# A change to a kernel

A Trainium2 kernel in Tile. Each change is traced through the code before it is run; then its result is given, and at the end why.

## The inputs

From the reference program:

~~~python
D_MODEL = 2048
BATCH = 1
SEQ = 512
DEPTH = 1
GRID_W = 64
R_HEADS = 16
R_HEAD_DIM = 64
R_WIDTH = R_HEADS * R_HEAD_DIM
DECAY_LORA = 64
ICLR_LORA = 64
A_Q_HEADS = 16
A_KV_HEADS = 4
A_HEAD_DIM = 64
A_GROUP = A_Q_HEADS // A_KV_HEADS
A_WIDTH = A_Q_HEADS * A_HEAD_DIM
A_KV_WIDTH = A_KV_HEADS * A_HEAD_DIM
AXIS_DIM = A_HEAD_DIM // 2
Q_BLOCK = 128
ROPE_THETA = 10000.0
N_BRANCHES = 2
NORM_EPS = 1e-6
GN_EPS = 64e-5
SHIFT_SIZES = (R_WIDTH, R_WIDTH, R_WIDTH, 2 * DECAY_LORA, 2 * ICLR_LORA)
SHIFT_WIDTH = 3 * R_WIDTH + 2 * DECAY_LORA + 2 * ICLR_LORA
REST_SIZES = (R_WIDTH, A_WIDTH, A_KV_WIDTH, A_KV_WIDTH, A_WIDTH, N_BRANCHES * D_MODEL)
D_IN = SHIFT_WIDTH + 2 * R_WIDTH // 2 * 1 + 2 * A_WIDTH + 2 * A_KV_WIDTH + N_BRANCHES * D_MODEL - R_WIDTH + R_WIDTH // 1 * 0
kernel_name = "hybrid_rwkv7_axial_gqa_gated_block"
_first_inputs = setup_inputs
_narrow_inputs = setup_inputs
~~~

The reference program's inputs, by name, type and shape:

~~~text
x: float32 [1, 512, 2048]
norm_g: float32 [1, 2048]
w_in: float32 [1, 2048, 11008]
shift_mu: float32 [1, 2, 3328]
w0: float32 [1, 2, 1024]
w_up: float32 [1, 2, 64, 1024]
a0: float32 [1, 2, 1024]
a_up: float32 [1, 2, 64, 1024]
k_k: float32 [1, 1024]
k_a: float32 [1, 1024]
r_k: float32 [1, 1024]
gn_w: float32 [1, 1024]
gn_b: float32 [1, 1024]
q_norm_g: float32 [1, 64]
k_norm_g: float32 [1, 64]
w_branch_rwkv: float32 [1, 1024, 2048]
w_branch_attn: float32 [1, 1024, 2048]
w_out: float32 [1, 2048, 2048]
final_norm_g: float32 [2048]
~~~

## The kernel

This version passes the check below.

~~~python
from contextlib import ExitStack, nullcontext
import numpy as np
import concourse.bass as bass
import concourse.tile as tile
from concourse import mybir
F32 = mybir.dt.float32
F32R = mybir.dt.float32r
AF = mybir.ActivationFunctionType
ALU = mybir.AluOpType
AX = mybir.AxisListType
PSUM = bass.MemoryType.PSUM
DRAM = bass.MemoryType.DRAM
T = 512
D = 2048
NKT = 16
C = 64
NC = T // C
NT = 8
NSTRIP = 86
HS = float(np.exp(-0.5))
NORM_EPS = 1e-6
GN_EPS = 64e-5
S_R, S_K, S_V, S_WD, S_AD, S_Z, S_Q, S_KA, S_VA, S_ZA, S_GR, S_GA = 0, 8, 16, 24, 25, 26, 34, 42, 44, 46, 54, 70
P_NG, P_MU0, P_MU1, P_W0, P_A0, P_KK, P_KA, P_RK, P_GW, P_GB, P_QG, P_KG = 0, 16, 42, 68, 84, 100, 108, 116, 124, 132, 140, 141
NPAR = 142
def constants():
    ident = np.eye(128, dtype=np.float32)
    s = np.arange(128)[:, None] % C
    t = np.arange(C)[None, :]
    mk = np.zeros((128, 2, 2, 2, C), np.float32)
    for d in range(2):
        strict = (t > s) if d == 0 else (t < s)
        incl = (t >= s) if d == 0 else (t <= s)
        mk[:, d, 0, 0], mk[:, d, 0, 1] = strict, incl
        mk[:, d, 1, 0], mk[:, d, 1, 1] = incl, strict
    reset = np.ones((128, T), np.float32)
    reset[:, ::C] = 0.0
    half = np.arange(128)[:, None] // C
    hs = (half == np.arange(2)[None, :]).astype(np.float32)
    blk = (half == np.arange(128)[None, :] // C).astype(np.float32)
    j = np.arange(32)[None, :]
    low = (np.arange(128)[:, None] % 32 > j).astype(np.float32)
    one = (np.arange(128)[:, None] % 32 == j).astype(np.float32)
    small = np.concatenate([ident, mk.reshape(128, 512), reset, hs, blk, low, one], axis=1)
    f32 = np.float32
    rows = T // 64
    row = np.repeat(np.arange(rows, dtype=f32), 64)
    col = np.tile(np.arange(64, dtype=f32), rows)
    freqs = (f32(10000.0) ** (-np.arange(0, 32, 2, dtype=f32) / f32(32))).astype(f32)
    ang = np.concatenate([row[:, None] * freqs, col[:, None] * freqs], axis=-1).astype(f32)
    cos, sin = np.cos(ang).astype(f32).T, np.sin(ang).astype(f32).T
    ch = (np.arange(128) % 64) // 2
    sign = np.where(np.arange(128) % 2 == 0, -1.0, 1.0).astype(f32)[:, None]
    rope = np.concatenate([cos[ch], sin[ch] * sign], axis=1)
    return np.ascontiguousarray(small), np.ascontiguousarray(rope)
K_ID, K_MK, K_RST, K_HS, K_BLK, K_LOW, K_ONE = 0, 128, 640, 1152, 1154, 1282, 1314
NCON = 1346
def layout(inputs):
    a = {n: np.asarray(v) for n, v in inputs.items()}
    cols = lambda v: v.reshape(-1, 128).T
    rep = lambda v: np.concatenate([v, v]).reshape(128, 1)
    mu = a["shift_mu"][0]
    par = np.concatenate([
        cols(a["norm_g"][0]), cols(mu[0]), cols(mu[1]),
        cols(a["w0"][0]), cols(a["a0"][0]),
        cols(a["k_k"][0]), cols(a["k_a"][0]), cols(a["r_k"][0]),
        cols(a["gn_w"][0]), cols(a["gn_b"][0]),
        rep(a["q_norm_g"][0]), rep(a["k_norm_g"][0])], axis=1)
    up = np.concatenate([a["w_up"][0], a["a_up"][0]])
    up = np.concatenate([up, up], axis=1)
    up = up.reshape(4, 128, NT, 128).transpose(2, 1, 0, 3)
    strips = lambda w, n: w.reshape(w.shape[0] // 128, 128, n, 128).transpose(2, 1, 0, 3)
    con, rope = constants()
    out = dict(
        x=a["x"][0], par=par, up=up,
        w_in=strips(a["w_in"][0], NSTRIP),
        wbr=strips(a["w_branch_rwkv"][0], 16),
        wba=strips(a["w_branch_attn"][0], 16),
        wo=a["w_out"][0].reshape(16, 128, 4, 512).transpose(2, 1, 0, 3),
        fg=np.broadcast_to(a["final_norm_g"][None], (128, D)),
        con=con, rope=rope)
    return {n: np.ascontiguousarray(v) for n, v in out.items()}
class Weave:
    UNIT = 650
    def __init__(self, dense):
        self.t = 0
        self.dense = dense
        self.tasks = []
        self.flags = {}
        self.seq = 0
    def flag(self, name, lag=0):
        self.flags[name] = self.t + lag
    def has(self, name):
        return name in self.flags and self.flags[name] <= self.t
    def add(self, prio, gen):
        self.tasks.append([prio, self.seq, self.t, None, gen])
        self.seq += 1
    def run(self, keep=False):
        while self.tasks or (not keep and not self.dense.empty()):
            ready = [k for k in self.tasks if k[2] <= self.t and (k[3] is None or self.has(k[3]))]
            if ready:
                k = min(ready)
                try:
                    cost, wait, need = next(k[4])
                    self.t += cost
                    k[2], k[3] = self.t + wait, need
                except StopIteration:
                    self.tasks.remove(k)
            elif self.dense.step(self):
                self.t += self.UNIT
            else:
                times = [k[2] for k in self.tasks if k[3] is None or k[3] in self.flags]
                times += [self.flags[k[3]] for k in self.tasks if k[3] in self.flags]
                times = [v for v in times if v > self.t]
                assert times, "stuck"
                self.t = min(times)
class Dense:
    AHEAD = 3
    def __init__(self, load, mult):
        self.load, self.mult = load, mult
        self.strips = []
        self.queue = []
        self.pending = None
    def add(self, spec, need=None):
        self.strips.append((need, spec))
    def empty(self):
        return not (self.strips or self.queue or self.pending)
    def _feed(self, weave):
        while len(self.queue) < self.AHEAD:
            if self.pending is None:
                for j, (need, spec) in enumerate(self.strips):
                    if need is None or weave.has(need):
                        del self.strips[j]
                        self.pending = [spec, 0]
                        if "pre" in spec:
                            spec["pre"]()
                        break
                else:
                    return
            spec, q = self.pending
            self.queue.append([spec, q, self.load(spec, q), 0])
            self.pending = [spec, q + 1] if q + 1 < spec["nq"] else None
    def step(self, weave):
        self._feed(weave)
        if not self.queue:
            return False
        part = self.queue[0]
        spec, q, w, j = part
        self.mult(spec, q, w, j)
        part[3] += 1
        if part[3] == 4:
            self.queue.pop(0)
            if q + 1 == spec["nq"]:
                spec["done"](spec["acc"])
                if "flag" in spec:
                    weave.flag(spec["flag"], 3000)
        return True
OPT = dict(manual=True, tls=True, sub="dve")
def context(nc):
    return tile.TileContext(nc, schedule_with_timeline_sim=OPT["tls"])
def emit(nc, tc, A, out, dbg=None):
    with (tc.manual_schedule(engines={mybir.EngineType.PE}) if OPT["manual"] else nullcontext()):
        emit_all(nc, tc, A, out, dbg)
def emit_all(nc, tc, A, out, dbg):
    ve, ac, po, pe, sp = nc.vector, nc.scalar, nc.gpsimd, nc.tensor, nc.sync
    def f(ap):
        return ap.bitcast(F32)
    def tap(name, ap):
        if dbg is not None and name in dbg:
            sp.dma_start(out=dbg[name], in_=ap)
    top = ExitStack()
    cp = top.enter_context(tc.tile_pool(name="cp", bufs=1))
    big = top.enter_context(tc.tile_pool(name="big", bufs=1))
    wp = top.enter_context(tc.tile_pool(name="wp", bufs=2))
    ps = top.enter_context(tc.tile_pool(name="ps", bufs=2, space=PSUM))
    dr = top.enter_context(tc.tile_pool(name="dr", bufs=1, space=DRAM))
    con = cp.tile([128, NCON], F32, name="con")
    par = cp.tile([128, NPAR], F32, name="par")
    ident = con[:, K_ID:K_ID + 128]
    mk = con[:, K_MK:K_MK + 512].rearrange("p (d e t) -> p d e t", d=2, e=2)
    rst = con[:, K_RST:K_RST + T]
    hs2 = con[:, K_HS:K_HS + 2]
    blk = cp.tile([128, 128], F32R, name="blk")
    der = cp.tile([128, 66], F32, name="der")
    mhalf = cp.tile([128, 16], F32, name="mhalf")
    c0 = der[:, 0:26]
    oka = der[:, 26:34]
    wah = der[:, 34:66]
    pc = lambda i: par[:, i:i + 1]
    ch = lambda ap: ap.rearrange("p (c t) -> p c t", t=C)
    lo_, hi_ = slice(0, 64), slice(64, 128)
    def rsqrt(dst, src, n):
        po.tensor_tensor(out=dst, in0=src, in1=mhalf[:, :n], op=ALU.pow)
    def split(dst_hi, dst_lo, src, eng=None):
        ac.copy(dst_hi, src)
        (eng or ve).tensor_tensor(out=dst_lo, in0=src, in1=f(dst_hi), op=ALU.subtract)
    fsp = dr.tile([NSTRIP - S_Z, 128, T], F32, name="fsp")
    osp = dr.tile([NT, 128, T], F32, name="osp")
    tsp = dr.tile([NT, 128, 4, T], F32, name="tsp")
    hh = big.tile([128, NKT, T], F32R, name="hh", tag="hi")
    hl = big.tile([128, NKT, T], F32R, name="hl", tag="lo")
    def load(spec, q):
        raw = wp.tile([128, 4, 128], F32, tag="raw", name="raw", bufs=4)
        sp.dma_start(out=raw, in_=spec["src"][:, q * 4:(q + 1) * 4, :])
        wh = wp.tile([128, 4, 128], F32R, tag="wh", name="wh", bufs=3)
        wl = wp.tile([128, 4, 128], F32R, tag="wl", name="wl", bufs=3)
        split(wh, wl, raw)
        return wh, wl
    def mult(spec, q, w, j):
        kt = q * 4 + j
        if kt == 0:
            spec["acc"] = ps.tile([128, T], F32, tag="acc", name="acc", bufs=2)
        acc, (xh, xl) = spec["acc"], spec["x"]
        last = kt == spec["nq"] * 4 - 1
        pe.matmul(acc, lhsT=w[0][:, j, :], rhs=xh[:, kt, :], start=(kt == 0), stop=False)
        pe.matmul(acc, lhsT=w[0][:, j, :], rhs=xl[:, kt, :], start=False, stop=False)
        pe.matmul(acc, lhsT=w[1][:, j, :], rhs=xh[:, kt, :], start=False, stop=last)
    dense = Dense(load, mult)
    W = Weave(dense)
    def strip(s, done, need=None, flag=None):
        spec = dict(src=A["w_in"][s], nq=4, x=(hh, hl), done=done)
        if flag:
            spec["flag"] = flag
        dense.add(spec, need)
    def shifted(acc, s, dst):
        ac.activation(dst, acc, AF.Copy, scale=c0[:, s:s + 1])
        ve.scalar_tensor_tensor(out=dst[:, 1:T], in0=acc[:, 0:T - 1], scalar=pc(P_MU0 + s), in1=dst[:, 1:T], op0=ALU.mult, op1=ALU.add)
        ve.scalar_tensor_tensor(out=dst[:, 0:T - 1], in0=acc[:, 1:T], scalar=pc(P_MU1 + s), in1=dst[:, 0:T - 1], op0=ALU.mult, op1=ALU.add)
    with tc.tile_pool(name="xp", bufs=1) as xp, tc.tile_pool(name="xps", bufs=3, space=PSUM) as xps:
        xt = []
        for tt in range(4):
            t_ = xp.tile([128, D], F32, name=f"x{tt}")
            sp.dma_start(out=t_, in_=A["x"][tt * 128:(tt + 1) * 128, :])
            xt.append(t_)
            if tt == 0:
                ac.dma_start(out=con, in_=A["con"])
                ac.dma_start(out=par, in_=A["par"])
        po.memset(mhalf, -0.5)
        ac.copy(blk, con[:, K_BLK:K_BLK + 128])
        ve.tensor_tensor(out=c0, in0=par[:, P_MU0:P_MU0 + 26], in1=par[:, P_MU1:P_MU1 + 26], op=ALU.add)
        ve.tensor_scalar(out=c0, in0=c0, scalar1=-1.0, scalar2=1.0, op0=ALU.mult, op1=ALU.add)
        ve.tensor_scalar(out=oka, in0=par[:, P_KA:P_KA + 8], scalar1=-1.0, scalar2=1.0, op0=ALU.mult, op1=ALU.add)
        ve.tensor_scalar(out=wah, in0=par[:, P_W0:P_W0 + 32], scalar1=0.5, scalar2=None, op0=ALU.mult)
        for tt in range(4):
            sq = xp.tile([128, D], F32, name="xsq", tag="xsq", bufs=1)
            ss = xp.tile([128, 2], F32, name=f"ss{tt}")
            ac.activation(sq, xt[tt], AF.Square, accum_out=ss[:, 0:1])
            ve.tensor_scalar(out=ss[:, 0:1], in0=ss[:, 0:1], scalar1=1.0 / D, scalar2=NORM_EPS, op0=ALU.mult, op1=ALU.add)
            rsqrt(ss[:, 1:2], ss[:, 0:1], 1)
            ve.tensor_scalar(out=xt[tt], in0=xt[tt], scalar1=ss[:, 1:2], scalar2=None, op0=ALU.mult)
        for kt in range(NKT):
            pt = xps.tile([128, T], F32, name="xT", tag="xT")
            for tt in range(4):
                pe.transpose(pt[:, tt * 128:(tt + 1) * 128], xt[tt][:, kt * 128:(kt + 1) * 128], ident)
            ac.activation(hh[:, kt, :], pt, AF.Copy, scale=pc(P_NG + kt))
            ve.scalar_tensor_tensor(out=hl[:, kt, :], in0=pt, scalar=pc(P_NG + kt), in1=f(hh[:, kt, :]), op0=ALU.mult, op1=ALU.subtract)
    ra = ExitStack()
    rw = ra.enter_context(tc.tile_pool(name="rw", bufs=1))
    pr_ = ra.enter_context(tc.tile_pool(name="psr", bufs=3, space=PSUM))
    def g_tile(nm):
        return pr_.tile([128, T], F32, tag="g", name=nm, bufs=3)
    def c_tile(nm):
        return pr_.tile([128, T], F32, tag="c", name=nm, bufs=3)
    AL = rw.tile([128, 2, NC, 2, 128], F32, name="AL")
    L2 = rw.tile([128, 2, NC, 2, 128], F32, name="L2")
    XP = rw.tile([128, 2, NC, 128], F32, name="XP")
    LQ = rw.tile([128, NC, 128], F32, name="LQ")
    po.memset(L2, 0.0)
    po.memset(XP, 0.0)
    po.memset(LQ, 0.0)
    L2b = L2.rearrange("p d c e (h t) -> p d c (e h) t", h=2)
    def temp(nm, dt=F32):
        return rw.tile([128, T], dt, name=nm, tag="e", bufs=4)
    st = rw.tile([128, 4, T], F32R, name="st", tag="bko")
    def lowrank_in(base, s):
        def done(acc):
            y = temp("lw")
            shifted(acc, s, y)
            if base == 0:
                ac.activation(y, y, AF.Tanh)
            for d in range(2):
                a0, b0 = (0, 64) if d == 0 else (64, 0)
                ac.copy(st[a0:a0 + 64, base + d], y[a0:a0 + 64])
                ve.tensor_tensor(out=st[b0:b0 + 64, base + d], in0=y[a0:a0 + 64], in1=f(st[a0:a0 + 64, base + d]), op=ALU.subtract)
        return done
    def lowrank():
        yield 0, 0, "ad"
        for i in range(NT):
            ur = rw.tile([128, 4, 128], F32, name="ur", tag="e", bufs=4)
            uh = rw.tile([128, 4, 128], F32R, name="uh", tag="e", bufs=4)
            ul = rw.tile([128, 4, 128], F32R, name="ul", tag="e", bufs=4)
            ac.dma_start(out=ur, in_=A["up"][i])
            split(uh, ul, ur)
            yield 0, 3000, None
            for j in range(4):
                pw = g_tile("pw")
                pe.matmul(pw, lhsT=uh[:, j, :], rhs=st[:, j], start=True, stop=False)
                pe.matmul(pw, lhsT=ul[:, j, :], rhs=st[:, j], start=False, stop=True)
                col = j * 8 + i
                la = temp("la0")
                ac.activation(la, pw, AF.Tanh, scale=0.5, bias=wah[:, col:col + 1])
                ac.dma_start(out=tsp[i, :, j], in_=la)
                yield 432, 600, None
            W.flag(f"low{i}", 3000)
        W.flag("low")
    rkv = {}
    def shift_strip(nm, i, s):
        def done(acc):
            dst = rw.tile([128, T], F32, name=nm, tag=nm)
            rkv[nm, i] = dst
            shifted(acc, s, dst)
        strip(s, done, need=None if i == 0 else f"B{i - 1}", flag=f"{nm}{i}")
    def filler(s):
        def done(acc):
            tg = wp.tile([128, T], F32, tag="tg", name="tg", bufs=2)
            if S_Q <= s < S_ZA:
                ac.copy(tg, acc)
            else:
                ac.activation(tg, acc, AF.Tanh, scale=0.5)
                if s < S_GR:
                    ve.scalar_tensor_tensor(out=tg, in0=tg, scalar=1.0, in1=acc, op0=ALU.add, op1=ALU.mult)
            ac.dma_start(out=fsp[s - S_Z], in_=tg)
        strip(s, done)
    fact = {}
    def stage_a(i):
        for nm in ("k", "r", "v"):
            yield 0, 0, f"{nm}{i}"
        yield 0, 0, f"low{i}"
        if i:
            yield 0, 0, f"B{i - 1}"
        k, r = rkv["k", i], rkv["r", i]
        la = rw.tile([128, 4, T], F32, name="la")
        sp.dma_start(out=la, in_=tsp[i])
        kk = rw.tile([128, T], F32, name="kk")
        sq = temp("sq")
        ac.activation(sq, k, AF.Square, scale=pc(P_KK + i))
        ac.activation(kk, k, AF.Copy, scale=pc(P_KK + i))
        yield 0, 1500, None
        pss = g_tile("pss")
        for tt in range(4):
            pe.matmul(pss[:, 2 * tt:2 * tt + 2], lhsT=sq[:, tt * 128:(tt + 1) * 128], rhs=hs2, start=True, stop=True)
        rs = rw.tile([128, 16], F32, name="rs")
        ve.tensor_scalar(out=rs[:, 0:8], in0=pss[:, 0:8], scalar1=1e-24, scalar2=None, op0=ALU.max)
        rsqrt(rs[:, 8:16], rs[:, 0:8], 8)
        rb = temp("rb").rearrange("p (t h c) -> p t h c", t=4, h=2)
        ve.tensor_copy(rb, rs[:, 8:16].rearrange("p (t h) -> p t h", h=2).unsqueeze(3).to_broadcast([128, 4, 2, C]))
        ve.tensor_scalar(out=la, in0=la, scalar1=0.5, scalar2=0.5, op0=ALU.mult, op1=ALU.add)
        yield 250, 4500, None
        prb = g_tile("prb")
        for tt in range(4):
            pe.transpose(prb[:, tt * 128:(tt + 1) * 128], rb[:, tt].rearrange("p h c -> p (h c)"), ident)
        ve.tensor_tensor(out=kk, in0=kk, in1=prb, op=ALU.mult)
        ks = rw.tile([128, T], F32, name="ks", bufs=2)
        dirs = []
        for d in range(2):
            sg, a = la[:, d], la[:, 2 + d]
            cs = rw.tile([128, T], F32, name=f"cs{d}")
            ve.tensor_tensor_scan(cs, rst, sg, 0.0, ALU.mult, ALU.add)
            if d == 0:
                po.tensor_tensor(out=sg, in0=cs, in1=sg, op=ALU.subtract)
                ci, ce = cs, sg
            else:
                ve.tensor_tensor(out=ch(cs), in0=ch(cs)[:, :, C - 1:C].to_broadcast([128, NC, C]), in1=ch(cs), op=ALU.subtract)
                po.tensor_tensor(out=sg, in0=cs, in1=sg, op=ALU.add)
                ci, ce = sg, cs
            ke = rw.tile([128, T], F32, name=f"ke{d}")
            ve.tensor_scalar(out=ke, in0=a, scalar1=pc(P_KA + i), scalar2=oka[:, i:i + 1], op0=ALU.mult, op1=ALU.add)
            po.tensor_tensor(out=ke, in0=ke, in1=k, op=ALU.mult)
            po.tensor_tensor(out=a, in0=a, in1=kk, op=ALU.mult)
            dirs.append((ci, ce, a, ke))
        po.tensor_tensor(out=ks, in0=dirs[0][3], in1=dirs[1][3], op=ALU.add)
        ve.scalar_tensor_tensor(out=ks, in0=r, scalar=pc(P_RK + i), in1=ks, op0=ALU.mult, op1=ALU.mult)
        fact[i] = (kk, ks, dirs)
        W.flag(f"A{i}", 6000)
        yield 428, 0, None
    def tile_task(i):
        yield 0, 0, f"A{i}"
        yield 0, 0, f"D{i - 1}" if i else "low"
        r, v = rkv["r", i], rkv["v", i]
        kk, ks, dirs = fact[i]
        BK = rw.tile([128, 2, NC, 128], F32, name="BK", tag="bko")
        PC = rw.tile([128, 2, NC], F32, name="PC")
        for d in range(2):
            ci, ce, b, ke = dirs[d]
            e = temp("e1")
            ac.activation(e, ce, AF.Exp, scale=-HS)
            for h0, eo, sl in ((0, 0, 0), (64, 1, 1)):
                ve.scalar_tensor_tensor(out=AL[h0:h0 + 64, d, :, eo, sl * C:(sl + 1) * C], in0=ch(kk)[h0:h0 + 64], scalar=-1.0,
                                        in1=ch(e)[h0:h0 + 64], op0=ALU.mult, op1=ALU.mult)
            e = temp("e2")
            ac.activation(e, ci, AF.Exp, scale=-HS)
            for h0, eo, sl in ((0, 0, 1), (64, 1, 0)):
                po.tensor_tensor(out=AL[h0:h0 + 64, d, :, eo, sl * C:(sl + 1) * C], in0=ch(r)[h0:h0 + 64], in1=ch(e)[h0:h0 + 64], op=ALU.mult)
            po.tensor_scalar(out=PC[:, d, :].unsqueeze(2), in0=ch(e)[:, :, C - 1:C] if d == 0 else ch(e)[:, :, 0:1],
                             scalar1=1.0, scalar2=0.0, op0=ALU.mult, op1=ALU.add)
            e = temp("e3")
            ac.activation(e, ci, AF.Exp, scale=HS)
            for src, s0 in ((b, 0), (ke, 1)):
                for h0 in (0, 64):
                    sl = s0 if h0 == 0 else 1 - s0
                    ve.tensor_tensor(out=BK[h0:h0 + 64, d, :, sl * C:(sl + 1) * C], in0=ch(src)[h0:h0 + 64], in1=ch(e)[h0:h0 + 64], op=ALU.mult)
        ch_, cl_ = temp("ch_", F32R), temp("cl_", F32R)
        split(ch_, cl_, ks, po)
        pv = g_tile("pv")
        for j in range(4):
            pe.transpose(pv[:, j * 128:(j + 1) * 128], v[:, j * 128:(j + 1) * 128], ident)
        VT = rw.tile([128, 4, 128], F32, name="VT")
        ac.copy(VT, pv.rearrange("p (j c) -> p j c", j=4))
        yield 428, 7500, None
        LB = rw.tile([128, 2, NC, C], F32, name="LB", tag="lb")
        for c in range(0, NC, 2):
            two = slice(c, c + 2)
            lr = []
            for eo in range(2):
                h0 = 64 * eo
                p_ = g_tile("lr").rearrange("p (d c t) -> p d c t", d=2, c=2)
                for d in range(2):
                    for j in range(2):
                        pe.matmul(p_[:, d, j, :], lhsT=BK[h0:h0 + 64, d, c + j, :], rhs=AL[h0:h0 + 64, d, c + j, eo, :], start=True, stop=True)
                lr.append(p_)
            m2 = lambda rows, eo, c0_, c1_: mk[rows, :, eo, c0_:c1_].unsqueeze(2).to_broadcast([64, 2, 2, c1_ - c0_])
            ac.copy(LB[lo_, :, two, :], lr[0][lo_, :, :, 0:C])
            ve.tensor_tensor(out=AL[hi_, :, two, 0, :], in0=lr[0][hi_], in1=m2(hi_, 0, 0, 128), op=ALU.mult)
            ve.tensor_tensor(out=L2[lo_, :, two, 0, C:128], in0=lr[0][lo_, :, :, C:128], in1=m2(lo_, 0, C, 128), op=ALU.mult)
            ac.copy(LB[hi_, :, two, :], lr[1][hi_, :, :, C:128])
            ve.tensor_tensor(out=AL[lo_, :, two, 1, :], in0=lr[1][lo_], in1=m2(lo_, 1, 0, 128), op=ALU.mult)
            ve.tensor_tensor(out=L2[hi_, :, two, 1, 0:C], in0=lr[1][hi_, :, :, 0:C], in1=m2(hi_, 1, 0, C), op=ALU.mult)
            yield 1720, 1000, None
        FT = rw.tile([128, 2, NC, 32], F32, name="FT")
        din = dr.tile([64, 32, 32], F32, name="din", bufs=2)
        dout = dr.tile([64, 32, 32], F32, name="dout", bufs=2)
        for q in range(4):
            b0 = (q % 2) * 32
            rows = slice(q * 32, q * 32 + 32)
            ve.transpose(FT[rows, 0], LB[rows, 0, :, b0:b0 + 32])
            ve.tensor_copy(FT[rows, 1], LB[rows, 1, :, b0:b0 + 32])
            sp.dma_start(out=din[q * 16:q * 16 + 16].rearrange("c s t -> s c t"), in_=FT[rows].rearrange("s d c t -> s (d c) t"))
        B = rw.tile([64, 32, 32], F32, name="B")
        sp.dma_start(out=B, in_=din)
        for q in range(4):
            rows = slice(q * 32, q * 32 + 32)
            ob, e0 = 32 - (q % 2) * 32, (q // 2) * 64
            ve.tensor_copy(LQ[rows, :, e0 + ob:e0 + ob + 32], LB[rows, q % 2, :, ob:ob + 32])
        tm = rw.tile([64, 256], F32, name="tm")
        se = ve if OPT["sub"] == "dve" else po
        for s in range(1, 31):
            n = 31 - s
            tv = tm[:, :n * s].rearrange("p (a b) -> p a b", b=s)
            se.tensor_tensor(out=tv, in0=B[:, s + 1:32, s:s + 1].to_broadcast([64, n, s]), in1=B[:, s:s + 1, 0:s].to_broadcast([64, n, s]), op=ALU.mult)
            se.tensor_tensor(out=B[:, s + 1:32, 0:s], in0=B[:, s + 1:32, 0:s], in1=tv, op=ALU.add)
        sp.dma_start(out=dout, in_=B)
        RR = rw.tile([128, 2, 2, NC, 32], F32, name="RR", tag="lb")
        Rs, RT = RR[:, 0], RR[:, 1]
        for q in range(4):
            rows = slice(q * 32, q * 32 + 32)
            sp.dma_start(out=Rs[rows].rearrange("s d c t -> s (d c) t"), in_=dout[q * 16:q * 16 + 16].rearrange("c s t -> s c t"))
        wide = lambda ap: ap.unsqueeze(1).to_broadcast([128, 2 * NC, 32])
        Rf = Rs.rearrange("p d c t -> p (d c) t")
        ve.tensor_tensor(out=Rf, in0=Rf, in1=wide(con[:, K_LOW:K_LOW + 32]), op=ALU.mult)
        ve.tensor_tensor(out=Rf, in0=Rf, in1=wide(con[:, K_ONE:K_ONE + 32]), op=ALU.add)
        ve.transpose(RT.rearrange("p d c t -> p (d c t)"), Rs.rearrange("p d c t -> p (d c t)"))
        XA = rw.tile([128, NC, 32], F32, name="XA")
        XB = rw.tile([128, NC, 32], F32, name="XB")
        X, XT = (Rs, RT), (RT, Rs)
        for q in range(4):
            rows = slice(q * 32, q * 32 + 32)
            ve.tensor_copy(XA[rows], X[q % 2][rows, q % 2])
        for q in range(4):
            rows = slice(q * 32, q * 32 + 32)
            ve.tensor_copy(XB[rows], XT[1 - q % 2][rows, 1 - q % 2])
            for d in range(2):
                ac.copy(XP[rows, d, :, q * 32:(q + 1) * 32], XT[d][rows, d])
        for d in range(2):
            for g in range(2):
                tb = g_tile("tb").rearrange("p (c h t) -> p c h t", c=4, h=2)
                for j in range(4):
                    pe.transpose(tb[:, j].rearrange("p h t -> p (h t)"), BK[:, d, 4 * g + j, :], ident)
                ac.copy(L2b[:, d, 4 * g:4 * g + 4, 0:4:3, :], tb)
                yield 428, 700, None
        pcf = g_tile("pcf")
        pe.matmul(pcf, lhsT=blk, rhs=ch_, start=True, stop=False)
        pe.matmul(pcf, lhsT=blk, rhs=cl_, start=False, stop=True)
        ve.tensor_tensor(out=ks, in0=pcf, in1=v, op=ALU.mult)
        W.flag(f"B{i}")
        yield 432, OPT.get("subwait", 34000), None
        pq = g_tile("pq").rearrange("p (c t) -> p c t", t=32)
        for c in range(NC):
            pe.matmul(pq[:, c, :], lhsT=LQ[:, c, :], rhs=XA[:, c, :], start=True, stop=True)
        for q in range(4):
            rows = slice(q * 32, q * 32 + 32)
            o0 = (q // 2) * 64 + 32 - (q % 2) * 32
            ac.copy(LQ[rows, :, o0:o0 + 32], pq[rows, 0:NC, :])
        yield 450, 1700, None
        px = g_tile("px").rearrange("p (c t) -> p c t", t=32)
        for c in range(NC):
            pe.matmul(px[:, c, :], lhsT=LQ[:, c, :], rhs=XB[:, c, :], start=True, stop=True)
        for q in range(4):
            rows = slice(q * 32, q * 32 + 32)
            o0 = (q // 2) * 64 + 32 - (q % 2) * 32
            ac.copy(XP[rows, q % 2, :, o0:o0 + 32], px[rows, 0:NC, :])
        yield 450, 0, None
        O = rw.tile([128, 2, 2 * NC, C], F32, name="O", tag="bko")
        SV = None
        for n in range(NC):
            cc = (n, NC - 1 - n)
            both = slice(n, 2 * NC - n, 2 * NC - 1 - 2 * n)
            if SV is None:
                SV = rw.tile([128, 2, 2, 2, C], F32, name="SV", bufs=2)
                po.memset(SV[0:64, :, 0, 0, :], 0.0)
                po.memset(SV[64:128, :, 1, 0, :], 0.0)
            for d in range(2):
                rv = (cc[d] % 2) * 64
                for eo, v0 in ((0, 64), (1, 0)):
                    src = VT[rv:rv + 64, cc[d] // 2, eo * C:(eo + 1) * C]
                    po.tensor_scalar(out=SV[v0:v0 + 64, d, eo], in0=src.unsqueeze(1).to_broadcast([64, 2, C]),
                                     scalar1=1.0, scalar2=0.0, op0=ALU.mult, op1=ALU.add)
            pa = c_tile("pa").rearrange("p (d e x) -> p d e x", d=2, e=4)
            for d in range(2):
                for eo in range(2):
                    pe.matmul(pa[:, d, eo, :], lhsT=AL[:, d, cc[d], eo, :], rhs=SV[:, d, eo, 0, :], start=True, stop=True)
            a0s = rw.tile([128, 2, C], F32, name="a0s", bufs=2)
            ac.copy(a0s[0:64], pa[0:64, :, 0, :])
            ac.copy(a0s[64:128], pa[64:128, :, 1, :])
            ac.copy(O[64:128, 0, both, :], pa[64:128, :, 0, :])
            ac.copy(O[0:64, 0, both, :], pa[0:64, :, 1, :])
            sd = rw.tile([128, 2, 2, C], F32, name="sd", bufs=2)
            if n < NC - 1:
                for d in range(2):
                    for eo in range(2):
                        h = slice(64 * eo, 64 * eo + 64)
                        po.tensor_scalar(out=sd[h, d, eo, :], in0=SV[h, d, eo, 0, :], scalar1=PC[h, d, cc[d]:cc[d] + 1], scalar2=0.0, op0=ALU.mult, op1=ALU.add)
            yield 450, 500, None
            pu = c_tile("pu").rearrange("p (d x) -> p d x", d=8)
            for d in range(2):
                pe.matmul(pu[:, d, :], lhsT=XP[:, d, cc[d], :], rhs=a0s[:, d, :], start=True, stop=True)
            ac.copy(SV[0:64, :, 0, 1, :], pu[0:64, 0:2, :])
            ac.copy(SV[64:128, :, 1, 1, :], pu[64:128, 0:2, :])
            yield 225, 500, None
            px2 = c_tile("px2").rearrange("p (d e x) -> p d e x", d=2, e=4)
            for d in range(2):
                for eo in range(2):
                    pe.matmul(px2[:, d, eo, :], lhsT=L2[:, d, cc[d], eo, :], rhs=SV[:, d, eo, 1, :], start=True, stop=True)
            if n < NC - 1:
                SN = rw.tile([128, 2, 2, 2, C], F32, name="SV", bufs=2)
                for d in range(2):
                    for eo in range(2):
                        h = slice(64 * eo, 64 * eo + 64)
                        ve.scalar_tensor_tensor(out=SN[h, d, eo, 0, :], in0=px2[h, d, eo, :], scalar=PC[h, d, cc[d]:cc[d] + 1], in1=sd[h, d, eo, :], op0=ALU.mult, op1=ALU.add)
                SV = SN
            ac.copy(O[64:128, 1, both, :], px2[64:128, :, 0, :])
            ac.copy(O[0:64, 1, both, :], px2[0:64, :, 1, :])
            if n < NC - 1:
                yield 450, 950, None
        ve.tensor_tensor(out=O[:, 0], in0=O[:, 0], in1=O[:, 1], op=ALU.add)
        ow = ch(temp("ow"))
        ve.tensor_tensor(out=ow, in0=O[:, 0, 0:NC, :], in1=O[:, 0, NC:2 * NC, :], op=ALU.add)
        W.flag(f"D{i}")
        W.add(2, stage_e(i, ow, ks))
        yield 450, 0, None
    def stage_e(i, ow, ks):
        s8 = rw.tile([128, 32], F32, name="s8")
        ve.tensor_reduce(out=s8[:, 0:8], in_=ow, axis=AX.X, op=ALU.add)
        ve.tensor_scalar(out=s8[:, 8:16], in0=s8[:, 0:8], scalar1=-1.0 / C, scalar2=None, op0=ALU.mult)
        ve.tensor_tensor(out=ow, in0=ow, in1=s8[:, 8:16].unsqueeze(2).to_broadcast([128, NC, C]), op=ALU.add)
        os_ = ch(temp("os_"))
        ac.activation(os_, ow, AF.Square)
        ve.tensor_reduce(out=s8[:, 16:24], in_=os_, axis=AX.X, op=ALU.add)
        ve.tensor_scalar(out=s8[:, 16:24], in0=s8[:, 16:24], scalar1=1.0 / C, scalar2=GN_EPS, op0=ALU.mult, op1=ALU.add)
        rsqrt(s8[:, 24:32], s8[:, 16:24], 8)
        ve.tensor_tensor(out=ow, in0=ow, in1=s8[:, 24:32].unsqueeze(2).to_broadcast([128, NC, C]), op=ALU.mult)
        gc = temp("gc")
        yield 0, 8500, None
        for g in range(2):
            pg = g_tile("pg").rearrange("p (c e t) -> p c e t", c=4, e=2)
            for j in range(4):
                pe.transpose(pg[0:64, j].rearrange("p e t -> p (e t)"), ow[:, 4 * g + j, :], ident)
            for eo, h0 in ((1, 0), (0, 64)):
                ac.copy(ch(gc)[h0:h0 + 64, 4 * g:4 * g + 4, :], pg[0:64, :, eo, :])
            yield 428, 0, None
        sz = rw.tile([128, T], F32, name="sz", tag="sz")
        sp.dma_start(out=sz, in_=fsp[i])
        ve.scalar_tensor_tensor(out=gc, in0=gc, scalar=pc(P_GW + i), in1=ks, op0=ALU.mult, op1=ALU.add)
        ve.scalar_tensor_tensor(out=gc, in0=gc, scalar=pc(P_GB + i), in1=sz, op0=ALU.add, op1=ALU.mult)
        po.dma_start(out=osp[i], in_=gc)
        tap(f"og{i}", gc)
    strip(S_WD, lowrank_in(0, S_WD), flag="wd")
    strip(S_AD, lowrank_in(2, S_AD), flag="ad")
    for i in range(NT):
        for nm, s in (("k", S_K), ("r", S_R), ("v", S_V)):
            shift_strip(nm, i, s + i)
    for s in [S_Z + j for j in range(8)] + [S_KA, S_KA + 1, S_VA, S_VA + 1] + [S_Q + j for j in range(8)] + [S_ZA + j for j in range(8)] + [S_GR + j for j in range(32)]:
        filler(s)
    W.add(4, lowrank())
    for i in range(NT):
        W.add(3, stage_a(i))
        W.add(0, tile_task(i))
    W.run(keep=True)
    ra.close()
    oap = top.enter_context(tc.tile_pool(name="oap", bufs=1))
    oah = oap.tile([128, NT, T], F32R, name="oah")
    oal = oap.tile([128, NT, T], F32R, name="oal")
    aa = ExitStack()
    at = aa.enter_context(tc.tile_pool(name="at", bufs=1))
    pa_ = aa.enter_context(tc.tile_pool(name="psa", bufs=2, space=PSUM))
    rope = at.tile([128, 2, T], F32, name="rope")
    sp.dma_start(out=rope, in_=A["rope"].rearrange("p (u t) -> p u t", u=2))
    KH = at.tile([128, 4, T], F32R, name="KH")
    KL = at.tile([128, 4, T], F32R, name="KL")
    VS = at.tile([128, 4, 4, 2, C], F32R, name="VS")
    swap = [j ^ 1 for j in range(32)]
    def p_tile(nm, tag):
        return pa_.tile([128, T], F32, tag=tag, name=nm, bufs=2)
    def reload(s):
        t_ = at.tile([128, T], F32, name="re", tag="re", bufs=4)
        sp.dma_start(out=t_, in_=fsp[s - S_Z])
        return t_
    def head_square(x):
        sq = at.tile([128, T], F32, name="hsq", tag="hsq", bufs=2)
        ac.activation(sq, x, AF.Square)
        return sq
    def head_rsqrt(sq, nm):
        pss = p_tile("hss", "pt")
        for tt in range(4):
            pe.matmul(pss[:, 2 * tt:2 * tt + 2], lhsT=sq[:, tt * 128:(tt + 1) * 128], rhs=hs2, start=True, stop=True)
        rs = at.tile([128, 16], F32, name=nm, bufs=2)
        ve.tensor_scalar(out=rs[:, 0:8], in0=pss[:, 0:8], scalar1=1.0 / C, scalar2=NORM_EPS, op0=ALU.mult, op1=ALU.add)
        rsqrt(rs[:, 8:16], rs[:, 0:8], 8)
        return rs[:, 8:16]
    def rotate(x):
        sw = at.tile([128, T], F32, name="sw", tag="sw", bufs=2)
        ve.stream_shuffle(sw, x, swap)
        po.tensor_tensor(out=sw, in0=sw, in1=rope[:, 1], op=ALU.mult)
        ve.tensor_tensor(out=x, in0=x, in1=rope[:, 0], op=ALU.mult)
        ve.tensor_tensor(out=x, in0=x, in1=sw, op=ALU.add)
    def k_task(j):
        acc = reload(S_KA + j)
        sq = head_square(acc)
        kx = at.tile([128, T], F32, name="kx", tag="qx", bufs=2)
        ac.activation(kx, acc, AF.Copy, scale=pc(P_KG))
        yield 0, 3500, None
        rs = head_rsqrt(sq, "krs")
        rb = at.tile([128, 4, 2, C], F32, name="krb", tag="hsq", bufs=2)
        ve.tensor_copy(rb, rs.rearrange("p (t h) -> p t h", h=2).unsqueeze(3).to_broadcast([128, 4, 2, C]))
        yield 250, 4000, None
        prb = p_tile("kprb", "pt")
        for tt in range(4):
            pe.transpose(prb[:, tt * 128:(tt + 1) * 128], rb[:, tt].rearrange("p h c -> p (h c)"), ident)
        ve.tensor_tensor(out=kx, in0=kx, in1=prb, op=ALU.mult)
        rotate(kx)
        for e in range(2):
            h, n, m = 2 * j + e, slice(64 * e, 64 * e + 64), slice(64 - 64 * e, 128 - 64 * e)
            ac.copy(KH[n, h], kx[n])
            ac.copy(KH[m, h], kx[n])
            ve.tensor_tensor(out=KL[n, h], in0=kx[n], in1=f(KH[n, h]), op=ALU.subtract)
            ve.tensor_tensor(out=KL[m, h], in0=kx[n], in1=f(KH[n, h]), op=ALU.subtract)
        W.flag(f"K{j}", 6000)
        yield 428, 0, None
    def v_task(j):
        vx = reload(S_VA + j)
        yield 0, 3500, None
        pv = p_tile("avT", "pt")
        for kt in range(4):
            pe.transpose(pv[:, kt * 128:(kt + 1) * 128], vx[:, kt * 128:(kt + 1) * 128], ident)
        pv = pv.rearrange("p (k h c) -> p h k c", k=4, h=2)
        for e in range(2):
            ac.copy(VS[:, 2 * j + e, :, 0, :], pv[:, e])
            ve.tensor_tensor(out=VS[:, 2 * j + e, :, 1, :], in0=pv[:, e], in1=f(VS[:, 2 * j + e, :, 0, :]), op=ALU.subtract)
        yield 428, 0, None
    Qs, heads = {}, {}
    def q_task(i):
        yield 0, 0, f"U{8 * (i - 1) - 1}" if i >= 2 else "KV"
        acc = reload(S_Q + i)
        sq = head_square(acc)
        qx = at.tile([128, T], F32, name="qx", tag="qx", bufs=2)
        ac.activation(qx, acc, AF.Copy, scale=pc(P_QG))
        rotate(qx)
        QQ = []
        for e in range(2):
            n, m = slice(64 * e, 64 * e + 64), slice(64 - 64 * e, 128 - 64 * e)
            Q = at.tile([128, T], F32R, name="Q", bufs=4)
            ac.copy(Q[n], qx[n])
            ve.tensor_tensor(out=Q[m], in0=qx[n], in1=f(Q[n]), op=ALU.subtract)
            QQ.append(Q)
        yield 0, 3500, None
        rs = head_rsqrt(sq, "qrs")
        qs = at.tile([128, 16], F32, name="qs", bufs=2)
        ve.tensor_scalar(out=qs[:, 0:8], in0=rs, scalar1=C ** -0.5, scalar2=None, op0=ALU.mult)
        ve.tensor_scalar(out=qs[:, 8:16], in0=rs, scalar1=-(C ** -0.5), scalar2=None, op0=ALU.mult)
        Qs[i] = (QQ, qs, at.tile([128, T], F32, name="oa", bufs=2))
        W.flag(f"Q{i}", 5000)
        yield 250, 0, None
    def unit(u):
        i, e, tt = u // 8, u // 4 % 2, u % 4
        kv = (2 * i + e) // 4
        yield 0, 0, f"Q{i}"
        yield 0, 0, f"K{kv // 2}"
        if u >= 3:
            yield 0, 0, f"U{u - 3}"
        QQ, qs, oa = Qs[i]
        Q = QQ[e]
        n = slice(64 * e, 64 * e + 64)
        tok = slice(tt * 128, (tt + 1) * 128)
        sc = p_tile("sc", "sc")
        pe.matmul(sc, lhsT=Q[:, tok], rhs=KH[:, kv], start=True, stop=False)
        pe.matmul(sc, lhsT=Q[:, tok], rhs=KL[:, kv], start=False, stop=True)
        st_ = at.tile([128, 4], F32, name="st_", bufs=4)
        ve.tensor_reduce(out=st_[:, 0:1], in_=sc, axis=AX.X, op=ALU.max)
        ve.tensor_tensor(out=st_[:, 1:2], in0=st_[:, 0:1], in1=qs[:, 8 + 2 * tt + e:9 + 2 * tt + e], op=ALU.mult)
        pr = at.tile([128, T], F32, name="pr", bufs=3)
        ac.activation(pr, sc, AF.Exp, scale=qs[:, 2 * tt + e:2 * tt + e + 1], bias=st_[:, 1:2], accum_out=st_[:, 2:3])
        ve.reciprocal(st_[:, 3:4], st_[:, 2:3])
        ve.tensor_scalar(out=pr, in0=pr, scalar1=st_[:, 3:4], scalar2=None, op0=ALU.mult)
        yield 432, 2600, None
        pt = p_tile("pT", "pt")
        for kt in range(4):
            pe.transpose(pt[:, kt * 128:(kt + 1) * 128], pr[:, kt * 128:(kt + 1) * 128], ident)
        ph = at.tile([128, T], F32R, name="ph", bufs=2)
        pl = at.tile([128, T], F32R, name="pl", bufs=2)
        split(ph, pl, pt)
        yield 428, 1300, None
        if tt == 0:
            heads[i, e] = p_tile("po", "po")
        pout = heads[i, e]
        for w_, p_ in ((0, ph), (1, pl)):
            for kt in range(4):
                pe.matmul(pout[:, tok], lhsT=VS[:, kv, kt].rearrange("p u c -> p (u c)"), rhs=p_[:, kt * 128:(kt + 1) * 128],
                          start=(w_ == 0 and kt == 0), stop=(w_ == 1 and kt == 3))
        if tt == 3:
            ov = at.tile([64, T], F32, name="ov", bufs=1)
            ac.copy(ov, pout[64:128])
            ve.tensor_tensor(out=oa[n], in0=pout[0:64], in1=ov, op=ALU.add)
            if e == 1:
                sz = reload(S_ZA + i)
                po.tensor_tensor(out=oa, in0=oa, in1=sz, op=ALU.mult)
                split(oah[:, i], oal[:, i], oa)
                tap(f"oa{i}", oa)
                if i == NT - 1:
                    W.flag("oa", 6000)
        W.flag(f"U{u}")
        yield 432, 0, None
    def kv_task():
        for j in range(2):
            yield from k_task(j)
            yield from v_task(j)
        W.flag("KV")
    W.add(0, kv_task())
    for i in range(NT):
        W.add(3, q_task(i))
    for u in range(64):
        W.add(10 + u, unit(u))
    W.run(keep=True)
    aa.close()
    br = aa.enter_context(tc.tile_pool(name="br", bufs=1))
    oq = br.tile([128, 2 * NT, T], F32R, name="oq")
    sa = br.tile([128, NKT, T], F32, name="sa")
    for i in range(NT):
        og = br.tile([128, T], F32, name="og", bufs=2)
        po.dma_start(out=og, in_=osp[i])
        split(oq[:, i], oq[:, NT + i], og, po)
    mm, gates = [], {}
    def share(d, src, x, s, last):
        def pre():
            t_ = br.tile([128, T], F32, name="tgm", bufs=3)
            po.dma_start(out=t_, in_=fsp[s - S_Z + d])
            gates[s, d] = t_
        def done(acc):
            tg = gates[s, d]
            if last and not mm:
                mm.append(big.tile([128, NKT, T], F32R, name="mh", tag="hi"))
                mm.append(big.tile([128, NKT, T], F32R, name="ml", tag="lo"))
            if not last:
                ve.scalar_tensor_tensor(out=sa[:, d], in0=tg, scalar=1.0, in1=acc, op0=ALU.add, op1=ALU.mult)
            else:
                ve.scalar_tensor_tensor(out=tg, in0=tg, scalar=1.0, in1=acc, op0=ALU.add, op1=ALU.mult)
                po.tensor_tensor(out=tg, in0=tg, in1=sa[:, d], op=ALU.add)
                split(mm[0][:, d], mm[1][:, d], tg)
                tap(f"m{d}", tg)
        dense.add(dict(src=src[d], nq=2, x=x, done=done, pre=pre))
    for d in range(NKT):
        share(d, A["wba"], (oah, oal), S_GA, False)
    for d in range(NKT):
        share(d, A["wbr"], (oq[:, 0:NT], oq[:, NT:2 * NT]), S_GR, True)
    W.run()
    aa.close()
    mh, ml = mm
    with tc.tile_pool(name="fo", bufs=1) as fo, tc.tile_pool(name="psf", bufs=6, space=PSUM) as pf:
        fg = fo.tile([128, D], F32, name="fg")
        sp.dma_start(out=fg, in_=A["fg"])
        res = [fo.tile([128, D], F32, name=f"res{tt}") for tt in range(4)]
        sqs = fo.tile([128, 4, 8], F32, name="sqs")
        for tt in range(4):
            sp.dma_start(out=res[tt], in_=A["x"][tt * 128:(tt + 1) * 128, :])
        for e in range(4):
            new = lambda: pf.tile([128, T], F32, tag="of", name="of", bufs=6)
            old = lambda: ps.tile([128, T], F32, tag="acc", name="acc", bufs=2)
            accs = [new(), new(), new(), new()] if e % 2 == 0 else [new(), new(), old(), old()]
            for dt in range(NKT):
                raw = wp.tile([128, 4, 128], F32, name="raw", tag="raw", bufs=4)
                rawf = raw.rearrange("p a b -> p (a b)")
                sp.dma_start(out=rawf, in_=A["wo"][e, :, dt, :])
                wh = wp.tile([128, 4, 128], F32R, tag="wh", name="wh", bufs=3)
                wl = wp.tile([128, 4, 128], F32R, tag="wl", name="wl", bufs=3)
                split(wh, wl, raw)
                whf, wlf = wh.rearrange("p a b -> p (a b)"), wl.rearrange("p a b -> p (a b)")
                for tt in range(4):
                    tok = slice(tt * 128, (tt + 1) * 128)
                    pe.matmul(accs[tt], lhsT=mh[:, dt, tok], rhs=whf, start=(dt == 0), stop=False)
                    pe.matmul(accs[tt], lhsT=mh[:, dt, tok], rhs=wlf, start=False, stop=False)
                    pe.matmul(accs[tt], lhsT=ml[:, dt, tok], rhs=whf, start=False, stop=(dt == NKT - 1))
            for tt in range(4):
                part = res[tt][:, e * 512:(e + 1) * 512]
                ve.scalar_tensor_tensor(out=part, in0=accs[tt], scalar=0.25, in1=part, op0=ALU.mult, op1=ALU.add)
                jk = fo.tile([128, T], F32, name="junk", bufs=2)
                ac.activation(jk, part, AF.Square, accum_out=sqs[:, tt, e:e + 1])
        for tt in range(4):
            s_ = sqs[:, tt]
            ve.tensor_reduce(out=s_[:, 4:5], in_=s_[:, 0:4], axis=AX.X, op=ALU.add)
            ve.tensor_scalar(out=s_[:, 5:6], in0=s_[:, 4:5], scalar1=1.0 / D, scalar2=NORM_EPS, op0=ALU.mult, op1=ALU.add)
            rsqrt(s_[:, 6:7], s_[:, 5:6], 1)
            ve.scalar_tensor_tensor(out=res[tt], in0=res[tt], scalar=s_[:, 6:7], in1=fg, op0=ALU.mult, op1=ALU.mult)
            sp.dma_start(out=out[tt * 128:(tt + 1) * 128, :], in_=res[tt])
    top.close()
def kernel(**inputs):
    import concourse.bacc as bacc
    from concourse.bass_utils import run_bass_kernel_spmd
    arrays = layout(inputs)
    nc = bacc.Bacc("TRN2", target_bir_lowering=False, num_devices=1)
    feed, A = {}, {}
    for n, v in arrays.items():
        feed[f"in_{n}_dram"] = v
        A[n] = nc.dram_tensor(f"in_{n}_dram", v.shape, mybir.dt.from_np(v.dtype), kind="ExternalInput").ap()
    out = nc.dram_tensor("out_0_dram", (T, D), F32, kind="ExternalOutput").ap()
    with context(nc) as tc:
        emit(nc, tc, A, out)
    r = run_bass_kernel_spmd(nc, [feed], core_ids=[0])
    return r.results[0]["out_0_dram"].reshape(1, T, D)
~~~

## The check

Each version is built for the chip and then run in the instruction-level simulator with its race detector on. The run must end, and the outputs must be finite and agree with the reference within bounds. A version can fail by a data race, a semaphore race, a deadlock, NaN or inf, wrong values, a read of memory that it has not written, or a refusal by the build. The simulator fills memory that was never written with NaN and refuses most reads of bytes that still belong to an earlier tile. Tile gives a tile its slot at its first write; tiles of one tag take their slots in the order in which the code first writes them, while other ready work may be reordered; a deadlock over slots is found when the kernel is built. The race detector takes semaphore waits and drains, with what follows from them, as order. Queue order serves between TensorE's matmuls and transposes, except in the row-tile case below; on another engine it does not order a compute instruction's write after an earlier compute instruction's read, whatever the distance. It also counts as data races, when nothing orders them, two engines on one PSUM bank and 32-partition quadrant, reads included; two matmuls from different row tiles of one tiling mode into one bank and quadrant; and two Pool instructions in which different Q7 cores both read or both write the same 16 partitions, the cores being counted from each operand's start partition. A wait on an engine's compute instruction covers its earlier compute instructions. Most reads of SBUF or PSUM bytes last written under another tensor's name are refused, padding included.

## Change 1, to the kernel above

~~~diff
--- before.py
+++ after.py
@@ -271,7 +271,7 @@
     L2b = L2.rearrange("p d c e (h t) -> p d c (e h) t", h=2)
     def temp(nm, dt=F32):
         return rw.tile([128, T], dt, name=nm, tag="e", bufs=4)
-    st = rw.tile([128, 4, T], F32R, name="st", tag="bko")
+    st = rw.tile([128, 4, T], F32R, name="st", tag="lb")
     def lowrank_in(base, s):
         def done(acc):
             y = temp("lw")
@@ -328,7 +328,7 @@
         yield 0, 0, f"low{i}"
         if i:
             yield 0, 0, f"B{i - 1}"
-        k, r = rkv["k", i], rkv["r", i]
+        k, r, v = rkv["k", i], rkv["r", i], rkv["v", i]
         la = rw.tile([128, 4, T], F32, name="la")
         sp.dma_start(out=la, in_=tsp[i])
         kk = rw.tile([128, T], F32, name="kk")
@@ -352,9 +352,11 @@
         ve.tensor_tensor(out=kk, in0=kk, in1=prb, op=ALU.mult)
         ks = rw.tile([128, T], F32, name="ks", bufs=2)
         dirs = []
+        BK = rw.tile([128, 2, NC, 128], F32, name="BK", tag="bko")
+        PC = rw.tile([128, 2, NC], F32, name="PC", bufs=2)
         for d in range(2):
             sg, a = la[:, d], la[:, 2 + d]
-            cs = rw.tile([128, T], F32, name=f"cs{d}")
+            cs = temp("cs0") if d == 0 else rw.tile([128, T], F32, name="cs1")
             ve.tensor_tensor_scan(cs, rst, sg, 0.0, ALU.mult, ALU.add)
             if d == 0:
                 po.tensor_tensor(out=sg, in0=cs, in1=sg, op=ALU.subtract)
@@ -363,50 +365,39 @@
                 ve.tensor_tensor(out=ch(cs), in0=ch(cs)[:, :, C - 1:C].to_broadcast([128, NC, C]), in1=ch(cs), op=ALU.subtract)
                 po.tensor_tensor(out=sg, in0=cs, in1=sg, op=ALU.add)
                 ci, ce = sg, cs
-            ke = rw.tile([128, T], F32, name=f"ke{d}")
+            ke = ks if d == 0 else temp("ke1")
             ve.tensor_scalar(out=ke, in0=a, scalar1=pc(P_KA + i), scalar2=oka[:, i:i + 1], op0=ALU.mult, op1=ALU.add)
             po.tensor_tensor(out=ke, in0=ke, in1=k, op=ALU.mult)
             po.tensor_tensor(out=a, in0=a, in1=kk, op=ALU.mult)
-            dirs.append((ci, ce, a, ke))
-        po.tensor_tensor(out=ks, in0=dirs[0][3], in1=dirs[1][3], op=ALU.add)
+            e2 = rw.tile([128, T], F32, name=f"e2{d}")
+            ac.activation(e2, ci, AF.Exp, scale=-HS)
+            ac.activation(ci, ci, AF.Exp, scale=HS)
+            ac.activation(ce, ce, AF.Exp, scale=-HS)
+            po.tensor_scalar(out=PC[:, d, :].unsqueeze(2), in0=ch(e2)[:, :, C - 1:C] if d == 0 else ch(e2)[:, :, 0:1],
+                             scalar1=1.0, scalar2=0.0, op0=ALU.mult, op1=ALU.add)
+            for src, s0 in ((a, 0), (ke, 1)):
+                for h0 in (0, 64):
+                    sl = s0 if h0 == 0 else 1 - s0
+                    ve.tensor_tensor(out=BK[h0:h0 + 64, d, :, sl * C:(sl + 1) * C], in0=ch(src)[h0:h0 + 64], in1=ch(ci)[h0:h0 + 64], op=ALU.mult)
+            dirs.append((ce, e2))
+        po.tensor_tensor(out=ks, in0=ks, in1=ke, op=ALU.add)
         ve.scalar_tensor_tensor(out=ks, in0=r, scalar=pc(P_RK + i), in1=ks, op0=ALU.mult, op1=ALU.mult)
-        fact[i] = (kk, ks, dirs)
+        fact[i] = (kk, ks, dirs, BK, PC)
         W.flag(f"A{i}", 6000)
         yield 428, 0, None
     def tile_task(i):
         yield 0, 0, f"A{i}"
         yield 0, 0, f"D{i - 1}" if i else "low"
         r, v = rkv["r", i], rkv["v", i]
-        kk, ks, dirs = fact[i]
-        BK = rw.tile([128, 2, NC, 128], F32, name="BK", tag="bko")
-        PC = rw.tile([128, 2, NC], F32, name="PC")
+        kk, ks, dirs, BK, PC = fact[i]
         for d in range(2):
-            ci, ce, b, ke = dirs[d]
-            e = temp("e1")
-            ac.activation(e, ce, AF.Exp, scale=-HS)
+            e1, e2 = dirs[d]
             for h0, eo, sl in ((0, 0, 0), (64, 1, 1)):
                 ve.scalar_tensor_tensor(out=AL[h0:h0 + 64, d, :, eo, sl * C:(sl + 1) * C], in0=ch(kk)[h0:h0 + 64], scalar=-1.0,
-                                        in1=ch(e)[h0:h0 + 64], op0=ALU.mult, op1=ALU.mult)
-            e = temp("e2")
-            ac.activation(e, ci, AF.Exp, scale=-HS)
+                                        in1=ch(e1)[h0:h0 + 64], op0=ALU.mult, op1=ALU.mult)
             for h0, eo, sl in ((0, 0, 1), (64, 1, 0)):
-                po.tensor_tensor(out=AL[h0:h0 + 64, d, :, eo, sl * C:(sl + 1) * C], in0=ch(r)[h0:h0 + 64], in1=ch(e)[h0:h0 + 64], op=ALU.mult)
-            po.tensor_scalar(out=PC[:, d, :].unsqueeze(2), in0=ch(e)[:, :, C - 1:C] if d == 0 else ch(e)[:, :, 0:1],
-                             scalar1=1.0, scalar2=0.0, op0=ALU.mult, op1=ALU.add)
-            e = temp("e3")
-            ac.activation(e, ci, AF.Exp, scale=HS)
-            for src, s0 in ((b, 0), (ke, 1)):
-                for h0 in (0, 64):
-                    sl = s0 if h0 == 0 else 1 - s0
-                    ve.tensor_tensor(out=BK[h0:h0 + 64, d, :, sl * C:(sl + 1) * C], in0=ch(src)[h0:h0 + 64], in1=ch(e)[h0:h0 + 64], op=ALU.mult)
-        ch_, cl_ = temp("ch_", F32R), temp("cl_", F32R)
-        split(ch_, cl_, ks, po)
-        pv = g_tile("pv")
-        for j in range(4):
-            pe.transpose(pv[:, j * 128:(j + 1) * 128], v[:, j * 128:(j + 1) * 128], ident)
-        VT = rw.tile([128, 4, 128], F32, name="VT")
-        ac.copy(VT, pv.rearrange("p (j c) -> p j c", j=4))
-        yield 428, 7500, None
+                (po if d else ve).tensor_tensor(out=AL[h0:h0 + 64, d, :, eo, sl * C:(sl + 1) * C], in0=ch(r)[h0:h0 + 64], in1=ch(e2)[h0:h0 + 64], op=ALU.mult)
+        yield 0, OPT.get('fwait',6000), None
         LB = rw.tile([128, 2, NC, C], F32, name="LB", tag="lb")
         for c in range(0, NC, 2):
             two = slice(c, c + 2)
@@ -426,7 +417,14 @@
             ve.tensor_tensor(out=AL[lo_, :, two, 1, :], in0=lr[1][lo_], in1=m2(lo_, 1, 0, 128), op=ALU.mult)
             ve.tensor_tensor(out=L2[hi_, :, two, 1, 0:C], in0=lr[1][hi_, :, :, 0:C], in1=m2(hi_, 1, 0, C), op=ALU.mult)
             yield 1720, 1000, None
-        FT = rw.tile([128, 2, NC, 32], F32, name="FT")
+        pv = g_tile("pv")
+        for j in range(4):
+            pe.transpose(pv[:, j * 128:(j + 1) * 128], v[:, j * 128:(j + 1) * 128], ident)
+        VT = rw.tile([128, 4, 128], F32, name="VT", bufs=1)
+        ac.copy(VT, pv.rearrange("p (j c) -> p j c", j=4))
+        ch_, cl_ = temp("ch_", F32R), temp("cl_", F32R)
+        split(ch_, cl_, ks, po)
+        FT = rw.tile([128, 2, NC, 32], F32, name="FT", tag="ft")
         din = dr.tile([64, 32, 32], F32, name="din", bufs=2)
         dout = dr.tile([64, 32, 32], F32, name="dout", bufs=2)
         for q in range(4):
@@ -459,8 +457,8 @@
         ve.tensor_tensor(out=Rf, in0=Rf, in1=wide(con[:, K_LOW:K_LOW + 32]), op=ALU.mult)
         ve.tensor_tensor(out=Rf, in0=Rf, in1=wide(con[:, K_ONE:K_ONE + 32]), op=ALU.add)
         ve.transpose(RT.rearrange("p d c t -> p (d c t)"), Rs.rearrange("p d c t -> p (d c t)"))
-        XA = rw.tile([128, NC, 32], F32, name="XA")
-        XB = rw.tile([128, NC, 32], F32, name="XB")
+        XX = rw.tile([128, 2, NC, 32], F32, name="XX", tag="ft")
+        XA, XB = XX[:, 0], XX[:, 1]
         X, XT = (Rs, RT), (RT, Rs)
         for q in range(4):
             rows = slice(q * 32, q * 32 + 32)
@@ -499,7 +497,7 @@
             o0 = (q // 2) * 64 + 32 - (q % 2) * 32
             ac.copy(XP[rows, q % 2, :, o0:o0 + 32], px[rows, 0:NC, :])
         yield 450, 0, None
-        O = rw.tile([128, 2, 2 * NC, C], F32, name="O", tag="bko")
+        O = rw.tile([128, 2, 2 * NC, C], F32, name="O", tag="lb")
         SV = None
         for n in range(NC):
             cc = (n, NC - 1 - n)
~~~

### Trace

1. Hunks in order.
 - `st` moves from tag `bko` to `lb`.
 - `stage_a` also binds `v`. It now allocates `BK` (`bko`) and `PC` (`bufs=2`).
 - `cs0` and `ke1` become `temp` tiles (tag `e`, 4 slots), and ke for d=0 is written into `ks`.
 - The exponentials, `PC` and the `BK` products move from `tile_task` to `stage_a`. New tiles are `e20` and `e21`.
 - `tile_task` builds only `AL`, with r·e2 on VectorE for d=0 and Pool for d=1, then yields 0, 6000.
 - `pv`, `VT`, `ch_` and `cl_` move behind the LB loop.
 - `FT` and a merged `XX` share tag `ft`. `O` moves to `lb`.

2. Space. Tag sizes per partition: `lb` grows from 4096 to 8192 B (`O` = 2·16·64·4, `st` = 4·512·4). `cs0`, `ke0` and `ke1` go (−6144), `e20` and `e21` come (+4096), `XA` and `XB` go (−2048), and `PC` gains 64. Net: 4096 − 6144 + 4096 − 2048 + 64 = +64.
 - Outside `rw`: `cp` 6792, `big` 65536, `wp` 24576.
 - `rw` after, large part: AL 16384, L2 16384, XP 8192, LQ 4096, e 8192, bko 8192, lb 8192, k/r/v 6144, la 8192, kk 2048, ks 4096.
 - `rw` after, the rest: cs1 2048, e2 4096, VT 2048, ft 2048, B 4096, tm 1024, SV 4096, a0s 1024, sd 2048, rs 64, PC 128, s8 128, sz 2048. `rw` totals 115008.
 - The sum is 211912 B before padding. The Trainium skill's SBUF page leaves about 208 KiB after the descriptor scratch, so it fits with about 900 B over.

3. Can tag `lb` (one slot) lock? The code order is `st`, then per tile `LB`, `RR`, `O`. `st` is last read by the `pw` matmuls for i=7. `tile_task(0)` passes `yield 0, 0, f"D{i - 1}" if i else "low"`, and "low" is set after lowrank's last yield. `LB` is last read by the `LQ` copies, before `RR`'s load. `RR` is last read by the `XA`, `XB` and `XP` copies, before `O`. `O` is last read by the `ow` add, which precedes `W.flag(f"D{i}")`, and `LB(i+1)` follows D{i}. Each release lies earlier in the code than the next first write, for i = 0, 3 and 7 alike.

4. Does early `BK(i+1)` overwrite `BK(i)`? `stage_a(i+1)` yields on `B{i}`. That flag stands after the last `BK(i)` readers, `pe.transpose(tb..., BK[:, d, 4 * g + j, :], ident)`. The scan chain after it reads `AL`, `XP`, `L2`, `SV`, `VT` and `PC`, never `BK`. Had `O` stayed in `bko`, tile i's `O` would have contended with `BK(i+1)`; the tag change removes that.

5. `PC(i)` lives through the chain of tile i while `stage_a(i+1)` writes another. Two slots hold these. `PC(i+2)` comes after B{i+1}, hence after D{i}, when the last `sd` and `SN` reads are already emitted.

6. Single-slot tiles now carried into `tile_task`: `la` (ce for d=0), `cs1`, `e20`, `e21` and `kk`. Their last reads for tile i are the `AL` products at its start, before B{i}; every rewrite is in `stage_a(i+1)`, behind B{i}. r is last read there too. v is read later now, by the `pv` transposes and by `in0=pcf, in1=v`, yet both precede B{i}, on which the next strips depend.

7. Tag `e`, four slots: can five tiles be live in code order?
 - Lowrank holds `uh` and `ul`, plus `ur` or `la0`. Beside it `stage_a(0)` holds `sq` or `rb` across a yield: four. In its third segment `rb` is read before `cs0` is written, and `cs0` is last read in d=0, before `ke1`: at most three.
 - `stage_e(i-1)` holds `ow` and `gc`, or `ow` and `os_`. `tile_task(i)` holds `ch_` and `cl_`: four. `stage_a(i+1)` cannot add to these, since `pcf` consumes `ch_` and `cl_` before B{i}.
 - After B{i}, `ow`, `gc` and one of `sq`, `rb`, `cs0`, `ke1` make three.
 No allocation waits for a reader later in code order, so no cycle appears.

8. Values. For d=0, `ci, ce = cs, sg`. `e2` takes exp(−HS·ci) before `ac.activation(ci, ci, AF.Exp, scale=HS)` overwrites it; the subtraction `sg = cs - sg` was emitted earlier. For d=1, ci is `la[:, 1]` and ce is `cs1`, also exponentiated after its last raw read. So dirs holds exp(−HS·ce) and exp(−HS·ci), as `AL` needs. `PC` takes column C−1 or 0 of `e2`, as before. `BK` multiplies `a` (already times kk) and `ke` by exp(HS·ci).

9. `ks`: d=0 writes ke0 into it and `BK` reads it. After the loop `ke` is `ke1`, so `in0=ks, in1=ke` is ke0 + ke1. `ks(i)` is read last in `stage_e(i)`, which waits about 8500 after D{i}. `ks(i+2)` needs B{i+1}, past 6000 + 4·2720 of waits and costs, so the reader is emitted first.

10. Unwritten bytes? `BK` gets both column halves on both partition halves. `XX` gets all four row groups in both halves before `pq` and `px`; `FT` is consumed by the `din` DMAs before it. `O`'s slice covers 0,15 at n=0, 3,12 at n=3 and 7,8 at n=7, in both rows and halves. All are written before read.

11. PSUM: `pv` takes one of three `g` banks after the last `lr` pair, in its own tile. The slot reuse waits for that bank's evacuation, and those evacuations need only earlier matmuls. Banks stay 2 + 3 + 3 = 8.

12. Engines: VectorE's new products start `AL`, `r` and `e2` at the same h0, so the quadrants match. Pool touches SBUF only. Could Pool's cores clash? `PC` reads `e21` from partition 0 and the d=1 product reads `e21[64:128]` from partition 64, so different cores read those 16-partition groups. They are separated by the `ks` add and the `A{i}` stage boundary; the ordering Tile emits is not in the printed lines. This stays a small open risk. The Pool writes at h0=0 and h0=64 go to separate partitions.

13. Weighing: no certain fault was found. The riskiest new access is `BK(i+1)` written during tile i's chain, closed by `yield 0, 0, f"B{i - 1}"` in `stage_a`. What remains is the Pool core question and the narrow space. The forecast is that the version should pass.

Verdict before the run: it passes the check (chance of passing: 77 in 100).

### Result

The version passed the check.

## Why change 1 passed

A near version deadlocked:

~~~text
DeadlockException: Deadlock detected!
Tile la_1838 (needed by I-1839, InstDMACopy from kernel.py::333) is waiting for a slot of tag 'la' (without tag= or offset=, a tile's tag is its name) of pool 'rw' (bufs=1); all of that tag's slots are held by la_833.
Tile pw_1016 (needed by I-1017, InstMatmult from kernel.py::297) is waiting for a slot of tag 'g' of pool 'psr' (bufs=3); all of that tag's slots are held by pw_1000, pw_978, pw_987.
Tile BK_923 (needed by I-936, InstTensorTensor from kernel.py::381) is waiting for a slot of tag 'bko' of pool 'rw' (bufs=1); all of that tag's slots are held by st_254.
[cut]
~~~

From that version to this one:

~~~diff
--- before.py
+++ after.py
@@ -272,5 +272,5 @@
     def temp(nm, dt=F32):
         return rw.tile([128, T], dt, name=nm, tag="e", bufs=4)
-    st = rw.tile([128, 4, T], F32R, name="st", tag="bko")
+    st = rw.tile([128, 4, T], F32R, name="st", tag="lb")
     def lowrank_in(base, s):
         def done(acc):
@@ -383,7 +383,5 @@
         po.tensor_tensor(out=ks, in0=ks, in1=ke, op=ALU.add)
         ve.scalar_tensor_tensor(out=ks, in0=r, scalar=pc(P_RK + i), in1=ks, op0=ALU.mult, op1=ALU.mult)
-        ch_, cl_ = temp("ch_", F32R), temp("cl_", F32R)
-        split(ch_, cl_, ks, po)
-        fact[i] = (kk, ks, dirs, BK, PC, ch_, cl_)
+        fact[i] = (kk, ks, dirs, BK, PC)
         W.flag(f"A{i}", 6000)
         yield 428, 0, None
@@ -392,5 +390,5 @@
         yield 0, 0, f"D{i - 1}" if i else "low"
         r, v = rkv["r", i], rkv["v", i]
-        kk, ks, dirs, BK, PC, ch_, cl_ = fact[i]
+        kk, ks, dirs, BK, PC = fact[i]
         for d in range(2):
             e1, e2 = dirs[d]
@@ -425,4 +423,6 @@
         VT = rw.tile([128, 4, 128], F32, name="VT", bufs=1)
         ac.copy(VT, pv.rearrange("p (j c) -> p j c", j=4))
+        ch_, cl_ = temp("ch_", F32R), temp("cl_", F32R)
+        split(ch_, cl_, ks, po)
         FT = rw.tile([128, 2, NC, 32], F32, name="FT", tag="ft")
         din = dr.tile([64, 32, 32], F32, name="din", bufs=2)
~~~

The place most likely to break is the moved `BK` write. `stage_a(0)` yields on `k0`, `r0`, `v0` and `low0`, the last set after lowrank's first trip, but not on "low", so it writes `BK` while lowrank's last trips still have to read `st`. With `st` in the one-slot tag `bko`, the `BK` product waits for readers that come later in the code.

The near version's message says this: `BK_923` waits for `bko`, held by `st_254`. Likely the blocked products keep `cs0` and then `ke1` in tag `e`, so the Tanh reads of `pw` find no slot. That fits `pw_1016` finding all three `g` slots held by `pw` tiles. The list is cut, so the full cycle is not printed.

Here `st` has `tag="lb"`. The next tile of that tag, `LB`, is written only after `yield 0, 0, f"D{i - 1}" if i else "low"`, and "low" follows lowrank's last trip. `bko` now holds only `BK`.

`ch_` and `cl_` also left `stage_a`. Kept there until `pcf`, they would take two of four `e` slots beside `uh` and `ul`, leaving none for `la0`: a likely second cycle, not run alone.

The deciding rule is stated by the check: a slot is given at the first write, in code order within a tag.

On a chip. No chip run of this version is shown, and a pass in the simulator leaves that open.

The trace in hindsight. The forecast was right. Step 3 decided it: it followed `st` in `lb` to the "low" yield. Step 7 supplied the tag `e` count, with `ch_` and `cl_` written after lowrank has ended. Step 4 explains the `bko` move by `O` alone and does not name the clash of `st` with `BK` that the near run shows. The byte sums (115008, 211912), the net of +64 and the `O` slices recount correctly. Step 12 rested on ordering that is not printed; the pass settles its Pool core doubt and the space doubt for this build and run in the simulator only.

To carry over. When a tile's first write moves to an earlier stage, check that every earlier tile of its one-slot tag has its last reader before that point in code order. Check also the temporaries that the moved code holds across a yield.
